# A change to a kernel

A Trainium2 kernel in Tile for eight cores. Each change is traced through the code before it is run; then its result is given, and at the end why.

## The inputs

From the reference program:

~~~python
D_MODEL = 1024
BATCH = 1
SEQ = 2048
DEPTH = 2
N_MIXERS = 2
N_LAYERS_A = (DEPTH + 1) // 2
N_LAYERS_B = DEPTH // 2
MIX_WIDTH = D_MODEL
CONV_WIDTH = 3
CONV_GROUPS = 8
POOL_WINDOWS = (2, 4, 8, 16)
N_POOL_GROUPS = len(POOL_WINDOWS)
POOL_GROUP_DIM = MIX_WIDTH // N_POOL_GROUPS
PLE_DIM = 256
EPS = 1e-6
kernel_name = "hybrid_shortconv_pool_ple_trunk"
_drawn_inputs = setup_float32
def setup_float32(seed: int = 0) -> dict:
    key = jax.random.key(0)
    ks = jax.random.split(key, 16)
    f32 = jnp.float32
    E, D, G = MIX_WIDTH, D_MODEL, POOL_GROUP_DIM
    nrm = lambda k, shape, fan_in: jax.random.normal(k, shape, f32) * (fan_in ** -0.5)
    gain = lambda k, shape: 1.0 + 0.02 * jax.random.normal(k, shape, f32)
    return {
        "x": jax.random.normal(ks[0], (BATCH, SEQ, D), f32),
        "p": jax.random.normal(ks[1], (DEPTH, BATCH, SEQ, PLE_DIM), f32),
        "norm_mix": gain(ks[2], (DEPTH, D)),
        "a_w_in": nrm(ks[3], (N_LAYERS_A, D, 4 * E), D),
        "a_w_conv": nrm(ks[4], (N_LAYERS_A, CONV_WIDTH, E), CONV_WIDTH),
        "a_w_out": nrm(ks[5], (N_LAYERS_A, E, D), E),
        "b_w_in": nrm(ks[6], (N_LAYERS_B, D, 2 * E), D),
        "b_w_grp": nrm(ks[7], (N_LAYERS_B, N_POOL_GROUPS, G, G), G),
        "b_scale": gain(ks[8], (N_LAYERS_B, E)),
        "b_w_out": nrm(ks[9], (N_LAYERS_B, E, D), E),
        "ple_norm": gain(ks[10], (DEPTH, D)),
        "ple_w_gate": nrm(ks[11], (DEPTH, D, D), D),
        "ple_w_proj": nrm(ks[12], (DEPTH, PLE_DIM, D), PLE_DIM),
        "final_norm": gain(ks[13], (D,)),
    }
def setup_float32(seed=0):
    import zlib
    import numpy as np
    out = dict(_drawn_inputs(seed))
    spreads = {}
    factors = {'b_scale': 25.352, 'ple_norm': 29.417, 'final_norm': 7.523}
    for name, (base, spread) in spreads.items():
        noise = np.random.default_rng([zlib.crc32(name.encode()), seed]).standard_normal(out[name].shape)
        drawn = base * np.exp(spread * noise) if base else spread * noise
        out[name] = __import__('jax').numpy.asarray(drawn.astype(out[name].dtype))
    for name, factor in factors.items():
        out[name] = (out[name] * factor).astype(out[name].dtype)
    return out
def setup_inputs():
    return {k: jnp.asarray(v).astype(jnp.bfloat16) for k, v in setup_float32(0).items()}
~~~

## The kernel

This version passes the check below.

~~~python
from contextlib import ExitStack
import numpy as np
import concourse.bass as bass
import concourse.tile as tile
from concourse import mybir
from concourse.libnrt import PhysicalAddress, get_dma_mask_from_physical, logical_to_physical_core_id
from concourse.masks import make_identity
F32 = mybir.dt.float32
BF = mybir.dt.bfloat16
ACT = mybir.ActivationFunctionType
ALU = mybir.AluOpType
P = 128
K = 8
D = 1024
T = 256
EPS = 1e-6
WINDOWS = (2, 4, 8, 16)
RG = [list(range(8))]
def input_shard_spec():
    s = ("core_a", "core_b", "hbm")
    return {
        "x": (None, s, None),
        "p": (None, None, s, None),
    }
def _core_table():
    t = np.zeros((8, 1 + 4 * 16), dtype=np.float32)
    for pid in range(8):
        t[pid, 0] = 0.0 if pid == 0 else 1.0
        for g, w in enumerate(WINDOWS):
            for i in range(16):
                t[pid, 1 + g * 16 + i] = 1.0 / min(pid * T + i + 1, w)
    return t
GROUPS = (range(1, 3), range(3, 6), range(6, 8))
QB = (80, 48)
def span(ranks):
    return slice(ranks.start, ranks[-1] + 1, ranks.step)
def gather_rank0(tc, cc, groups, sems, dst, src):
    relay_sem = sems[0]
    def phys(arm, r):
        return logical_to_physical_core_id(arm.logical - arm.logical % 8 + r, arm.node_id_4)
    for arm in tc.SwitchCoreId([mybir.EngineType.Pool]):
        r = arm.logical % 8
        def mask(a, b):
            return get_dma_mask_from_physical(phys(arm, a), phys(arm, b))
        def count(a, b):
            return bin(mask(a, b)).count("1")
        def put(slot, data, sem, to):
            pa = PhysicalAddress.from_phys(phys(arm, to), node_id=arm.node_id_4)
            cc.remote_dma(dst[:, slot, :], data, remote_sem=sem, pid=pa.pnc, routing_id=pa.rid, dma_engine_mask=mask(r, to))
        def sem_of(slot):
            return [sem for sem, ranks in zip(sems, groups) if slot in ranks][0]
        def via(k):
            return 4 if k == 6 else k
        if r == 0:
            cc.wait_entry_barrier(synchronizes=[dst])
            for sem, ranks in zip(sems, groups):
                cc.wait_inc(sem, sum(count(via(k), 0) for k in ranks), acquire=[dst[:, span(ranks), :]])
        elif via(r) != r:
            put(r, src, relay_sem, via(r))
        else:
            if r == 4:
                cc.wait_entry_barrier(synchronizes=[dst[:, 6, :]])
            put(r, src, sem_of(r), 0)
            if r == 4:
                cc.wait_inc(relay_sem, count(6, 4), acquire=[dst[:, 6, :]])
                put(6, dst[:, 6, :], sem_of(6), 0)
def kernel(tc, ins, outs):
    nc = tc.nc
    out = outs[0].rearrange("b s d -> (b s) d") if len(outs[0].shape) == 3 else outs[0]
    table = nc.inline_tensor(_core_table(), name="core_table")
    pid_s = nc.sync.partition_id()
    pid_v = nc.vector.partition_id()
    prev_v = nc.vector.snap((pid_v + 7) % 8)
    prev_g = nc.gpsimd.snap((nc.gpsimd.partition_id() + 7) % 8)
    with ExitStack() as st:
        _kernel(tc, nc, ins, out, table, pid_s, prev_v, prev_g, st)
def _kernel(tc, nc, ins, out, table, pid_s, prev_v, prev_g, st):
    x, p = ins["x"], ins["p"]
    const = st.enter_context(tc.sbuf_pool(name="const", bufs=1))
    wp = st.enter_context(tc.sbuf_pool(name="wp", bufs=6))
    ap = st.enter_context(tc.sbuf_pool(name="acts", bufs=1))
    tp = st.enter_context(tc.sbuf_pool(name="tmp", bufs=2))
    pp = st.enter_context(tc.psum_pool(name="ps", bufs=6))
    sp = st.enter_context(tc.psum_pool(name="stat", bufs=2))
    st.enter_context(tc.manual_schedule(engines={mybir.EngineType.PE, mybir.EngineType.DVE, mybir.EngineType.Activation, mybir.EngineType.Pool}))
    V, S, G, PE = nc.vector, nc.scalar, nc.gpsimd, nc.tensor
    def a4(name):
        return ap.tile([P, K, T], BF, name=name, tag="a4", bufs=8)
    def k2(name):
        return ap.tile([P, D], BF, name=name, tag="k2", bufs=8)
    def b16(name):
        return tp.tile([P, 2, T], BF, name=name, tag="b16", bufs=6)
    def f32(name):
        return tp.tile([P, 2, T], F32, name=name, tag="f32", bufs=2)
    def psum():
        return pp.tile([P, 512], F32, name="acc")
    def pair(ps):
        return ps[:].rearrange("p (j t) -> p j t", j=2)
    xt = []
    for i in range(2):
        t = k2(f"x{i}")
        t = t[:].rearrange("p (a n) -> p a n", a=2)
        nc.sync.dma_start(out=t, in_=x[0, :, i * 512 : (i + 1) * 512].rearrange("(a q) n -> q a n", a=2))
        xt.append(t)
    vrowa = const.tile([16, P], BF, name="vrowa")
    S.dma_start(out=vrowa[:], in_=ins["norm_mix"].rearrange("l (k p) -> (l k) p", p=P))
    ones = const.tile([P, 512], BF, name="ones")
    V.memset(ones[:], 1.0)
    half = const.tile([P, 2], F32, name="half")
    V.memset(half[:], -0.5)
    inv = const.tile([P, 1], BF, name="inv")
    V.memset(inv[:], 1.0 / D)
    warm = const.tile([P, 2], BF, name="warm")
    S.activation(out=warm[:], in_=half[:], func=ACT.Sigmoid)
    ident = const.tile([P, P], BF, name="ident")
    make_identity(nc, ident[:])
    vrow = const.tile([56, P], BF, name="vrow")
    G.dma_start(out=vrow[0:16, :], in_=ins["ple_norm"].rearrange("l (k p) -> (l k) p", p=P))
    G.dma_start(out=vrow[16:40, :], in_=ins["a_w_conv"].rearrange("a c (k p) -> (a c k) p", p=P))
    G.dma_start(out=vrow[40:48, :], in_=ins["b_scale"].rearrange("a (k p) -> (a k) p", p=P))
    G.dma_start(out=vrow[48:56, :], in_=ins["final_norm"].rearrange("(k p) -> k p", p=P))
    ctab = const.tile([P, 65], F32, name="ctab")
    G.dma_start(out=ctab[:], in_=table[bass.ds(G.partition_id(), 1), :].broadcast_to([P, 65]))
    def wunit(src, c0, name, step=4):
        t = wp.tile([P, K, D], BF, name="w", tag="w")
        v = src.rearrange("(k q) n -> q k n", q=P)
        for h in range(2):
            for kk in range(0, K, step):
                nc.sync.dma_start(
                    out=t[:, kk : kk + step, h * 512 : h * 512 + 512],
                    in_=v[:, kk : kk + step, c0 + h * 512 : c0 + h * 512 + 512],
                )
        return t
    def wproj(l):
        t = wp.tile([P, 2, D], BF, name="wsmall", bufs=3)
        nc.sync.dma_start(out=t[:], in_=ins["ple_w_proj"][l].rearrange("(k q) n -> q k n", q=P))
        return t
    w_in = ins["a_w_in"][0]
    wc = wunit(w_in, D, "c", step=2)
    wv = wunit(w_in, 2 * D, "v")
    ptok = []
    for l in range(2):
        t = ap.tile([P, 2, 256], BF, name=f"ptok{l}")
        nc.sync.dma_start(out=t[:], in_=p[l, 0].rearrange("(a q) e -> q a e", q=P))
        ptok.append(t)
    wb = wunit(w_in, 0, "b")
    wz = wunit(w_in, 3 * D, "z")
    wpj0 = wproj(0)
    wo = wunit(ins["a_w_out"][0], 0, "oa")
    wg0 = wunit(ins["ple_w_gate"][0], 0, "g0")
    wu = wunit(ins["b_w_in"][0], 0, "u")
    wpj1 = wproj(1)
    wz2 = wunit(ins["b_w_in"][0], D, "z2")
    wgrp = wp.tile([P, 4, 2, 256], BF, name="wsmall", bufs=3)
    nc.sync.dma_start(out=wgrp[:], in_=ins["b_w_grp"][0].rearrange("g (k q) n -> q g k n", q=P))
    wob = wunit(ins["b_w_out"][0], 0, "ob")
    wg1 = wunit(ins["ple_w_gate"][1], 0, "g1")
    fg = const.tile([P, D], BF, name="fg")
    nc.sync.dma_start(out=fg[:], in_=ins["final_norm"].rearrange("(o d) -> o d", o=1).broadcast_to([P, D]))
    def dummies(n):
        ps = sp.tile([P, 512], F32, name="stat")
        for _ in range(n):
            PE.matmul(ps[:], lhsT=ones[:, 0:P], rhs=ones[:], start=True, stop=True)
    def kouter(w, act, prs, hook=None):
        tl = [psum() for _ in prs]
        for k in range(K):
            for i, pr in enumerate(prs):
                for j in range(2):
                    m = 2 * pr + j
                    PE.matmul(tl[i][:, j * T : (j + 1) * T], lhsT=w[:, k, m * P : (m + 1) * P], rhs=act[:, k, :], start=(k == 0 and j == 0), stop=(k == K - 1), skip_group_check=True)
            if hook and k in hook:
                hook[k]()
        return tl
    def mouter(w, act, pr, hook=None):
        ps = psum()
        for j in range(2):
            if j and hook:
                hook()
            m = 2 * pr + j
            for k in range(K):
                PE.matmul(ps[:, j * T : (j + 1) * T], lhsT=w[:, k, m * P : (m + 1) * P], rhs=act[:, k, :], start=(k == 0 and j == 0), stop=(k == K - 1), skip_group_check=True)
        return ps
    def phase(w, act, epi):
        for pr in range(4):
            epi(pr, mouter(w, act, pr))
    def rpow(ms, n, name, q=P):
        me = tp.tile([P, 2], F32, name=name + "m")
        V.tensor_scalar(out=me[0:q, 0:n], in0=ms, scalar1=EPS, scalar2=None, op0=ALU.add)
        r = tp.tile([P, 2], F32, name=name)
        G.tensor_tensor(out=r[0:q, 0:n], in0=me[0:q, 0:n], in1=half[0:q, 0:n], op=ALU.pow)
        return r
    def diag(r):
        dg = []
        for a in range(2):
            t = tp.tile([P, P], BF, name="dg")
            V.tensor_scalar(out=t[:], in0=ident[:], scalar1=r[:, a : a + 1], scalar2=None, op0=ALU.mult)
            dg.append(t)
        return dg
    def rbcast(dg, stat, name):
        for a in range(2):
            PE.matmul(stat[:, a * P : (a + 1) * P], lhsT=ones[:, 0:P], rhs=dg[a][:], start=(a == 0), stop=True, skip_group_check=True)
        R = ap.tile([P, T], BF, name=name)
        S.copy(out=R[:], in_=stat[:, 0:T])
        return R
    def stats(sq, stat, halves=(0, 1)):
        for i, k in enumerate(range(K)):
            for a in halves:
                PE.matmul(stat[:, 256 + a : 257 + a], lhsT=sq[:, k, a * P : (a + 1) * P], rhs=inv[:], start=(k == 0 and a == halves[0]), stop=(k == K - 1), skip_group_check=True)
    def scale_w(E, w, g, k, h=None):
        sl = slice(0, D) if h is None else slice(h * 512, h * 512 + 512)
        if E is S:
            S.activation(out=w[:, k, sl], in_=w[:, k, sl], func=ACT.Copy, scale=col(g, k))
        else:
            E.tensor_scalar(out=w[:, k, sl], in0=w[:, k, sl], scalar1=col(g, k), scalar2=None, op0=ALU.mult)
    def bc(R):
        return R[:].unsqueeze(1).broadcast_to([P, 2, T])
    dummies(4)
    vps = pp.tile([P, 16], BF, name="acc")
    vecm = const.tile([P, 16], F32, name="vecm")
    xtp = [pp.tile([P, 4, T], BF, name="acc") for _ in range(2)]
    ssx = const.tile([P, 4], F32, name="ssx")
    PE.transpose(vps[:], vrowa[:], ident[0:16, 0:16])
    V.tensor_copy(vecm[:], vps[:])
    for i in range(2):
        for k in range(4):
            for a in range(2):
                PE.transpose(xtp[i][:, k, a * P : (a + 1) * P], xt[i][:, a, k * P : (k + 1) * P], ident[:])
        for a in range(2):
            sq = tp.tile([P, 512], BF, name="sqx", tag="f32", bufs=2)
            S.activation(out=sq[:], in_=xt[i][:, a, :], func=ACT.Square, scale=1.0 / 32, accum_out=ssx[:, 2 * i + a : 2 * i + a + 1])
    h = ap.tile([P, K, T], BF, name="h")
    xg = a4("xg")
    for k, n in ((0, 1), (1, 1), (2, 2), (4, 2), (6, 2)):
        V.tensor_tensor(
            out=xg[:, k : k + n, :], in0=xtp[k // 4][:, k % 4 : k % 4 + n, :],
            in1=vecm[:, k : k + n].unsqueeze(2).broadcast_to([P, n, T]), op=ALU.mult,
        )
    msx = const.tile([P, 2], F32, name="msx")
    G.tensor_tensor(out=msx[:], in0=ssx[:, 0:2], in1=ssx[:, 2:4], op=ALU.add)
    G.tensor_scalar(out=msx[:], in0=msx[:], scalar1=EPS, scalar2=None, op0=ALU.add)
    rx = tp.tile([P, 2], F32, name="rx")
    G.tensor_tensor(out=rx[:], in0=msx[:], in1=half[:], op=ALU.pow)
    dgx = diag(rx)
    for i in range(2):
        S.copy(out=h[:, i * 4 : i * 4 + 4, :], in_=xtp[i][:])
    vec = const.tile([P, 56], F32, name="vec")
    def col(i, k):
        if i < 2:
            return vecm[:, i * 8 + k : i * 8 + k + 1]
        return vec[:, (i - 2) * 8 + k : (i - 2) * 8 + k + 1]
    GM0, GM1, GP0, GP1, CW, SC = 0, 1, 2, 3, 4, 7
    statx = sp.tile([P, 512], F32, name="stat")
    ev = {}
    def cr():
        ev["R"] = rbcast(dgx, statx, "Rx")
    c_sb = a4("c_sb")
    xn = a4("xn")
    R2 = ap.tile([P, T], F32, name="R2")
    g1 = kouter(wc, xg, (0, 1), {6: cr})
    Rx = ev["R"]
    V.tensor_tensor(out=R2[:], in0=Rx[:], in1=Rx[:], op=ALU.mult)
    def epi_c(pr, ps):
        V.tensor_tensor(out=c_sb[:, 2 * pr : 2 * pr + 2, :], in0=pair(ps), in1=bc(R2), op=ALU.mult)
    epi_c(0, g1[0])
    epi_c(1, g1[1])
    for pr in range(4):
        V.tensor_tensor(out=xn[:, 2 * pr : 2 * pr + 2, :], in0=xg[:, 2 * pr : 2 * pr + 2, :], in1=bc(Rx), op=ALU.mult)
    g2 = kouter(wc, xg, (2, 3))
    epi_c(2, g2[0])
    epi_c(3, g2[1])
    vps = pp.tile([P, 56], BF, name="acc")
    PE.transpose(vps[:], vrow[:], ident[0:56, 0:56])
    S.copy(out=vec[:], in_=vps[:])
    dgain = k2("dgain")[:].rearrange("p (k c) -> p k c", k=K)
    for k in range(K):
        S.activation(out=dgain[:, k, :], in_=ident[:], func=ACT.Copy, scale=vec[:, 48 + k : 49 + k])
    idm = const.tile([P, P], BF, name="idm")
    V.tensor_scalar(out=idm[:], in0=ident[:], scalar1=1.0 / D, scalar2=None, op0=ALU.mult)
    r1q = const.tile([P, 1], F32, name="r1q")
    meq = const.tile([P, 2], F32, name="meq")
    V.memset(meq[:], 1.0)
    cv = ap.tile([P, K, T + 2], BF, name="cv", tag="halo")
    cvx = ap.tile([P, K, 2], BF, name="cvx")
    cve = ap.tile([P, 8, K, 2], BF, name="cve")
    def epi_v(pr, ps):
        V.tensor_tensor(out=cv[:, 2 * pr : 2 * pr + 2, 2:], in0=pair(ps), in1=c_sb[:, 2 * pr : 2 * pr + 2, :], op=ALU.mult)
    yc = a4("yc")
    def conv(pr):
        for m in (2 * pr, 2 * pr + 1):
            t0 = tp.tile([P, T], F32, name="cw0", tag="cw", bufs=4)
            S.activation(out=t0[:, 2:], in_=cv[:, m, 4:], func=ACT.Copy, scale=col(CW + 2, m))
            t1 = tp.tile([P, T], F32, name="cw1", tag="cw", bufs=4)
            V.scalar_tensor_tensor(out=t1[:, 2:], in0=cv[:, m, 3 : T + 1], scalar=col(CW + 1, m), in1=t0[:, 2:], op0=ALU.mult, op1=ALU.add)
            V.scalar_tensor_tensor(out=yc[:, m, 2:], in0=cv[:, m, 2:T], scalar=col(CW, m), in1=t1[:, 2:], op0=ALU.mult, op1=ALU.add)
    epi_v(0, mouter(wv, xg, 0))
    epi_v(1, mouter(wv, xg, 1))
    conv(0)
    epi_v(2, mouter(wv, xg, 2))
    conv(1)
    epi_v(3, mouter(wv, xg, 3))
    V.tensor_copy(cvx[:], cv[:, :, T : T + 2])
    with tc.collective(replica_groups=RG, shared_outs=[cve[:]], sems=1) as cc:
        inc = cc.remote_dma_broadcast_einops(
            cve[:].rearrange("p r k t -> p r (k t)"), cvx[:].rearrange("p k t -> p (k t)"), remote_sem=cc.sems[0], repeat="R p f -> S p R f"
        )
        cc.wait_inc(cc.sems[0], inc, acquire=[cve[:]])
    G.tensor_scalar(
        out=cv[:, :, 0:2], in0=cve[:, bass.ds(prev_g, 1), :, :].rearrange("p r k t -> p (r k) t"),
        scalar1=ctab[:, 0:1], scalar2=None, op0=ALU.mult,
    )
    acc2 = None
    for i in range(3):
        t = ap.tile([P, K, 2], F32, name=f"cfix{i}")
        G.tensor_tensor(
            out=t[:], in0=cv[:, :, i : i + 2], in1=vec[:, (CW - 2 + i) * 8 : (CW - 1 + i) * 8].unsqueeze(2).broadcast_to([P, K, 2]), op=ALU.mult
        )
        if acc2 is not None:
            G.tensor_tensor(out=t[:], in0=t[:], in1=acc2[:], op=ALU.add)
        acc2 = t
    G.tensor_copy(yc[:, :, 0:2], acc2[:])
    H = 16
    ue = ap.tile([P, 8, K, H], BF, name="ue")
    ex = ExitStack()
    cu = ex.enter_context(tc.collective(replica_groups=RG, shared_outs=[ue[:]], sems=1))
    pT = []
    for l in range(2):
        t = ap.tile([P, 2, T], BF, name=f"pT{l}")
        ps = pp.tile([P, 2, T], BF, name="acc")
        for e in range(2):
            for a in range(2):
                PE.transpose(ps[:, e, a * P : (a + 1) * P], ptok[l][:, a, e * P : (e + 1) * P], ident[:])
        S.copy(out=t[:], in_=ps[:])
        pT.append(t)
    bsb = a4("bsb")
    def epi_b(pr, ps):
        S.copy(out=bsb[:, 2 * pr : 2 * pr + 2, :], in_=pair(ps))
    epi_b(0, mouter(wb, xn, 0))
    conv(2)
    epi_b(1, mouter(wb, xn, 1))
    conv(3)
    epi_b(2, mouter(wb, xn, 2))
    epi_b(3, mouter(wb, xn, 3))
    y = yc
    for pr in range(4):
        sl = slice(2 * pr, 2 * pr + 2)
        V.tensor_tensor(out=y[:, sl, :], in0=yc[:, sl, :], in1=bsb[:, sl, :], op=ALU.mult)
    ma = y
    def epi_z(pr, ps):
        sl = slice(2 * pr, 2 * pr + 2)
        sg = b16("sg")
        S.activation(out=sg[:], in_=pair(ps), func=ACT.Sigmoid)
        zy = b16("zy")
        V.tensor_tensor(out=zy[:], in0=pair(ps), in1=y[:, sl, :], op=ALU.mult)
        V.tensor_tensor(out=ma[:, sl, :], in0=sg[:], in1=zy[:], op=ALU.mult)
    phase(wz, xn, epi_z)
    pj0 = a4("pj0")
    for pr in range(4):
        ps = psum()
        for j in range(2):
            m = 2 * pr + j
            for e in range(2):
                PE.matmul(ps[:, j * T : (j + 1) * T], lhsT=wpj0[:, e, m * P : (m + 1) * P], rhs=pT[0][:, e, :], start=(e == 0 and j == 0), stop=(e == 1), skip_group_check=True)
        S.copy(out=pj0[:, 2 * pr : 2 * pr + 2, :], in_=pair(ps))
    for k in range(4):
        scale_w(S, wg0, GP0, k)
    pid_a = S.partition_id()
    for k in (4, 5):
        scale_w(V, wg0, GP0, k)
    for k in (6, 7):
        scale_w(G, wg0, GP0, k)
    sq0 = a4("sq0")
    def epi_oa(pr, ps):
        sl = slice(2 * pr, 2 * pr + 2)
        V.tensor_tensor(out=h[:, sl, :], in0=pair(ps), in1=h[:, sl, :], op=ALU.add)
        S.activation(out=sq0[:, sl, :], in_=h[:, sl, :], func=ACT.Square)
    g1 = kouter(wo, ma, (0, 1))
    epi_oa(0, g1[0])
    epi_oa(1, g1[1])
    for pr in (2, 3):
        epi_oa(pr, mouter(wo, ma, pr))
    hbw = ap.tile([P, K * T + P - QB[1]], BF, name="hb", tag="a4", bufs=8)
    V.memset(hbw[:, K * T :], 0.0)
    hb = hbw[:, 0 : K * T].rearrange("p (k t) -> p k t", k=K)
    sq1 = a4("sq1")
    for k in (0, 1, 2):
        scale_w(V, wu, GM1, k)
    for k in (3, 4):
        scale_w(S, wu, GM1, k)
    def norm_first(w, act, sq, name, k_stat):
        stat = sp.tile([P, 512], F32, name="stat")
        g1 = kouter(w, act, (0, 1), {k_stat: lambda: stats(sq, stat)})
        dg = diag(rpow(stat[:, 256:258], 2, "r"))
        ev = {}
        def f():
            ev["R"] = rbcast(dg, stat, name)
        if k_stat < 5:
            f()
            g2 = [mouter(w, act, 2), mouter(w, act, 3)]
        else:
            g2 = [mouter(w, act, 2, f), mouter(w, act, 3)]
        return g1 + g2, ev["R"]
    gt, R0 = norm_first(wg0, h, sq0, "R0", 3)
    for k in (5, 6, 7):
        scale_w(G, wu, GM1, k)
    gts, gss = {}, {}
    def gate_t(pr):
        gts[pr] = f32("gt")
        V.tensor_tensor(out=gts[pr][:], in0=pair(gt[pr]), in1=bc(R0), op=ALU.mult)
        gss[pr] = b16("gs")
        S.activation(out=gss[pr][:], in_=gts[pr][:], func=ACT.Sigmoid)
    gate_t(0)
    for pr in range(4):
        if pr < 3:
            gate_t(pr + 1)
        sl = slice(2 * pr, 2 * pr + 2)
        q = b16("gq")
        V.tensor_tensor(out=q[:], in0=gss[pr][:], in1=pj0[:, sl, :], op=ALU.mult)
        V.tensor_tensor(out=hb[:, sl, :], in0=q[:], in1=h[:, sl, :], op=ALU.add)
        S.activation(out=sq1[:, sl, :], in_=hb[:, sl, :], func=ACT.Square)
    u = ap.tile([P, K, H + T], BF, name="u", tag="halo")
    ux = ap.tile([P, K, H], BF, name="ux")
    for k in (0, 1):
        scale_w(S, wz2, GM1, k)
    for k in (4, 5, 6, 7):
        scale_w(V, wz2, GM1, k)
    ut, R1 = norm_first(wu, hb, sq1, "R1", 6)
    for k in (2, 3):
        scale_w(S, wz2, GM1, k)
    def epi_u(pr):
        V.tensor_tensor(out=u[:, 2 * pr : 2 * pr + 2, H:], in0=pair(ut[pr]), in1=bc(R1), op=ALU.mult)
    d = a4("d")
    hn1 = a4("hn1")
    def win_sum(E, g):
        w = WINDOWS[g]
        cur = u[:, 2 * g : 2 * g + 2, H:]
        sh, n = 1, T
        while sh < w:
            nxt = tp.tile([P, 2, T], F32, name=f"win{sh}", tag="win" if E is V else "winp", bufs=2 if E is V else 3)
            E.tensor_tensor(out=nxt[:, :, 0 : n - sh], in0=cur[:, :, sh:n], in1=cur[:, :, 0 : n - sh], op=ALU.add)
            cur = nxt
            n -= sh
            sh *= 2
        return cur
    def win_mean(g, cur):
        w = WINDOWS[g]
        sl = slice(2 * g, 2 * g + 2)
        V.scalar_tensor_tensor(out=d[:, sl, H:], in0=cur[:, :, H - w + 1 : T - w + 1], scalar=1.0 / w, in1=u[:, sl, 2 * H :], op0=ALU.mult, op1=ALU.subtract)
    epi_u(0)
    epi_u(1)
    for pr in range(4):
        sl = slice(2 * pr, 2 * pr + 2)
        V.tensor_tensor(out=hn1[:, sl, :], in0=hb[:, sl, :], in1=bc(R1), op=ALU.mult)
    cur1 = win_sum(G, 1)
    epi_u(2)
    epi_u(3)
    V.tensor_copy(ux[:], u[:, :, T:])
    inc = cu.remote_dma_broadcast_einops(
        ue[:].rearrange("p r k t -> p r (k t)"), ux[:].rearrange("p k t -> p (k t)"), remote_sem=cu.sems[0], repeat="R p f -> S p R f"
    )
    cu.wait_inc(cu.sems[0], inc, acquire=[ue[:]])
    ex.close()
    cur2 = win_sum(G, 2)
    pj1 = k2("pj1")
    for n in range(2):
        ps = psum()
        for e in range(2):
            PE.matmul(ps[:], lhsT=pT[1][:, e, 0:P], rhs=wpj1[:, e, n * 512 : (n + 1) * 512], start=(e == 0), stop=(e == 1))
        S.copy(out=pj1[:, n * 512 : (n + 1) * 512], in_=ps[:])
    pjb_t = k2("pjb")
    pjb = pjb_t[:].rearrange("p (m t) -> p m t", m=K)
    for i in range(2):
        ps = psum()
        for j in range(4):
            m = 4 * i + j
            for e in range(2):
                PE.matmul(ps[:, j * P : (j + 1) * P], lhsT=wpj1[:, e, m * P : (m + 1) * P], rhs=pT[1][:, e, P:], start=(e == 0 and j == 0), stop=(e == 1), skip_group_check=True)
        S.copy(out=pjb[:, 4 * i : 4 * i + 4, :], in_=ps[:].rearrange("p (j t) -> p j t", j=4))
    szb = a4("szb")
    def epi_z2(pr, ps, later=False):
        sg = b16("sg2")
        S.activation(out=sg[:], in_=pair(ps), func=ACT.Sigmoid)
        zs = b16("zs")
        for j in range(2):
            S.activation(out=zs[:, j, :], in_=ps[:, j * T : (j + 1) * T], func=ACT.Copy, scale=col(SC, 2 * pr + j))
        def f():
            V.tensor_tensor(out=szb[:, 2 * pr : 2 * pr + 2, :], in0=sg[:], in1=zs[:], op=ALU.mult)
        if later:
            return f
        f()
    win_mean(0, win_sum(V, 0))
    win_mean(3, win_sum(V, 3))
    epi_z2(0, mouter(wz2, hn1, 0))
    V.tensor_scalar(
        out=u[:, :, 0:H], in0=ue[:, bass.ds(prev_v, 1), :, :].rearrange("p r k t -> p (r k) t"),
        scalar1=ctab[:, 0:1], scalar2=None, op0=ALU.mult,
    )
    cur, n = u, 2 * H
    em = ap.tile([P, K, H], F32, name="em")
    for g, w in enumerate(WINDOWS):
        sh = w // 2
        e = ap.tile([P, K, 2 * H], F32, name=f"edge{g}", tag="edge", bufs=2)
        V.tensor_tensor(out=e[:, 2 * g :, 0 : n - sh], in0=cur[:, 2 * g :, sh:n], in1=cur[:, 2 * g :, 0 : n - sh], op=ALU.add)
        cur = e
        n -= sh
        V.tensor_tensor(
            out=em[:, 2 * g : 2 * g + 2, :], in0=e[:, 2 * g : 2 * g + 2, n - H : n],
            in1=ctab[:, 1 + 16 * g : 17 + 16 * g].unsqueeze(1).broadcast_to([P, 2, H]), op=ALU.mult,
        )
    V.tensor_tensor(out=d[:, :, 0:H], in0=em[:], in1=u[:, :, H : 2 * H], op=ALU.subtract)
    win_mean(1, cur1)
    epi_z2(1, mouter(wz2, hn1, 1))
    win_mean(2, cur2)
    epi_z2(2, mouter(wz2, hn1, 2))
    last_z = epi_z2(3, mouter(wz2, hn1, 3), True)
    for k in (0, 1, 2):
        scale_w(S, wg1, GP1, k)
    for k in (5, 6, 7):
        scale_w(G, wg1, GP1, k)
    mb = a4("mb")
    for g in range(4):
        ps = psum()
        for j in range(2):
            for k in range(2):
                PE.matmul(ps[:, j * T : (j + 1) * T], lhsT=wgrp[:, g, k, j * P : (j + 1) * P], rhs=d[:, 2 * g + k, :], start=(k == 0 and j == 0), stop=(k == 1), skip_group_check=True)
        if g == 2:
            last_z()
        V.tensor_tensor(out=mb[:, 2 * g : 2 * g + 2, :], in0=pair(ps), in1=szb[:, 2 * g : 2 * g + 2, :], op=ALU.mult)
    for k in (3, 4):
        scale_w(V, wg1, GP1, k)
    sq2 = a4("sq2")
    oea = wp.tile([P, 8, D], BF, name="oea", tag="w")
    oeb = [wp.tile([P, 8, D], BF, name=f"oeb{b}", tag="w") for b in range(2)]
    ova = out.rearrange("(r a q) n -> a q r n", a=2, q=P)[0]
    ovt = out.rearrange("(r t) n -> t r n", t=T)
    ta = slice(0, P)
    def store(groups, dst, got, own, q, pid):
        q.dma_start(out=dst[:, 0, :], in_=own, cond=pid == 0)
        for ranks in groups:
            nc.sync.dma_start(out=dst[:, span(ranks), :], in_=got[:, span(ranks), :], cond=pid_s == 0)
    def ob_mm(ps, j, m, k, ts, first):
        n = ts.stop - ts.start
        PE.matmul(ps[:, j * n : (j + 1) * n], lhsT=wob[:, k, m * P : (m + 1) * P], rhs=mb[:, k, ts], start=first, stop=(k == K - 1), skip_group_check=True)
    def ob_epi(m, nm, ps, ts, sq=False):
        n = ts.stop - ts.start
        sl = slice(m, m + nm)
        V.tensor_tensor(out=hb[:, sl, ts], in0=ps[:, 0 : nm * n].rearrange("p (j t) -> p j t", j=nm), in1=hb[:, sl, ts], op=ALU.add)
        if sq:
            S.activation(out=sq2[:, sl, ts], in_=hb[:, sl, ts], func=ACT.Square)
    def ob_group(m, nm, ts, hook=None):
        ps = psum()
        for j in range(nm):
            for k in range(K):
                ob_mm(ps, j, m + j, k, ts, k == 0 and j == 0)
            if j == 0 and hook:
                hook()
        return ps
    LO, HI, ALL = range(4), range(4, 8), range(8)
    qw = sq2[:, :, P:]
    V.memset(qw[:, :, QB[1] :], 0.0)
    class Part:
        def __init__(self, b):
            self.b = b
            self.n = n = QB[b]
            self.tb = slice(b * QB[0], b * QB[0] + n)
            self.ts = slice(P + self.tb.start, P + self.tb.stop)
            self.rows = slice(0, n)
            self.op, self.o, self.sg = None, None, {}
            self.nb = 2 if b else 4
        def win(self, k):
            return hbw[:, k * T + self.ts.start : k * T + self.ts.start + P]
        def mm(self, ms, ks):
            n = self.n
            if ks[0] == 0 and ms[0] == 0:
                self.gp = [psum() for _ in range(8 // self.nb)]
            for m in ms:
                j = m % self.nb
                for k in ks:
                    PE.matmul(self.gp[m // self.nb][:, j * n : (j + 1) * n], lhsT=wg1[:, k, m * P : (m + 1) * P], rhs=hb[:, k, self.ts], start=(k == 0 and j == 0), stop=(k == K - 1), skip_group_check=True)
        def gram(self, ks):
            if ks[0] == 0:
                self.stat = sp.tile([P, 512], F32, name="stat")
            for k in ks:
                PE.matmul(self.stat[:, 256 : 256 + self.n], lhsT=self.win(k), rhs=hb[:, k, self.ts], start=(k == 0), stop=(k == K - 1), skip_group_check=True)
        def mean(self, c):
            w = self.rows
            junk = tp.tile([P, self.n], BF, name="junkq", bufs=1)
            V.scalar_tensor_tensor(out=junk[w, :], in0=self.stat[w, 256 : 256 + self.n], scalar=EPS * D, in1=idm[w, w], op0=ALU.add, op1=ALU.mult, accum_out=meq[w, c : c + 1])
        def rpow(self, r):
            self.mean(0)
            G.tensor_tensor(out=r[self.rows, 0:1], in0=meq[self.rows, 0:1], in1=half[self.rows, 0:1], op=ALU.pow)
        def rdiag(self, r):
            w = self.rows
            self.dg = tp.tile([P, self.n], BF, name="dgq")
            V.tensor_scalar(out=self.dg[w, :], in0=ident[w, w], scalar1=r[w, 0:1], scalar2=None, op0=ALU.mult)
        def rmm(self):
            PE.matmul(self.stat[:, 0 : self.n], lhsT=ones[self.rows, 0:P], rhs=self.dg[self.rows, :], start=True, stop=True, skip_group_check=True)
        def rcopy(self):
            self.Rb = tp.tile([P, self.n], BF, name="Rq")
            V.tensor_copy(self.Rb[:], self.stat[:, 0 : self.n])
        def scale_t(self, m, nm):
            n = self.n
            t = tp.tile([P, nm, n], F32, name="tq", **(dict(tag="cw", bufs=4) if self.b else dict(tag="f32", bufs=2)))
            j = m % self.nb
            V.tensor_tensor(out=t[:], in0=self.gp[m // self.nb][:, j * n : (j + nm) * n].rearrange("p (j t) -> p j t", j=nm), in1=self.Rb[:].unsqueeze(1).broadcast_to([P, nm, n]), op=ALU.mult)
            self.sg[m] = qw[:, m : m + nm, 0:n] if self.b else tp.tile([P, nm, n], BF, name="sgq", tag="b16", bufs=6)[:]
            S.activation(out=self.sg[m], in_=t[:], func=ACT.Sigmoid)
        def gate(self, m, n):
            V.tensor_tensor(out=self.sg[m], in0=self.sg[m], in1=pjb[:, m : m + n, self.tb], op=ALU.mult)
        def add(self, m, n):
            sl = slice(m, m + n)
            V.tensor_tensor(out=hb[:, sl, self.ts], in0=self.sg[m], in1=hb[:, sl, self.ts], op=ALU.add)
        def turn(self, ks):
            if self.op is None:
                self.op = [psum(), psum()]
            for k in ks:
                PE.matmul(self.op[k // 4][:, k % 4 * P : (k % 4 + 1) * P], lhsT=self.win(k), rhs=dgain[:, k, :], start=(k % 4 == 0), stop=True, skip_group_check=True)
        def double(self):
            self.h2 = tp.tile([P, K, self.n], BF, name="h2", tag="f32", bufs=2)
            V.tensor_scalar(out=self.h2[:], in0=hb[:, :, self.ts], scalar1=2.0, scalar2=None, op0=ALU.mult)
        def gram_q(self, ks):
            for k in ks:
                for rhs in (self.h2[:, k, :], qw[:, k, 0 : self.n]):
                    PE.matmul(self.stat[:, 256 : 256 + self.n], lhsT=qw[:, k, :], rhs=rhs, start=False, stop=(k == K - 1), skip_group_check=True)
        def turn_q(self, ks):
            for k in ks:
                PE.matmul(self.op[k // 4][:, k % 4 * P : (k % 4 + 1) * P], lhsT=qw[:, k, :], rhs=dgain[:, k, :], start=False, stop=True, skip_group_check=True)
        def norm3(self):
            self.r = tp.tile([P, 1], F32, name="r3q")
            self.rpow(self.r)
        def scale_o(self, c, n, eng):
            if self.o is None:
                self.o = k2(f"ob{self.b}")
            w = self.rows
            src, dst = self.op[c // 512][w, c % 512 : c % 512 + n], self.o[w, c : c + n]
            if eng is S:
                S.activation(out=dst, in_=src, func=ACT.Copy, scale=self.r[w, 0:1])
            else:
                V.tensor_scalar(out=dst, in0=src, scalar1=self.r[w, 0:1], scalar2=None, op0=ALU.mult)
        def send(self, cc, groups, sems):
            dst, src = oeb[self.b][self.rows, :, :], self.o[self.rows, :]
            gather_rank0(tc, cc, groups, sems, dst, src)
            store(groups, ovt[self.ts], dst, src, *((S, pid_a) if self.b else (nc.sync, pid_s)))
    with tc.collective(replica_groups=RG, shared_outs=[oea[:], oeb[0][:], oeb[1][:]], sems=9) as cc:
        tl = [psum() for _ in range(2)]
        for k in range(K):
            for pr in range(2):
                for j in range(2):
                    ob_mm(tl[pr], j, 2 * pr + j, k, ta, k == 0 and j == 0)
        ob_epi(0, 2, tl[0], ta, True)
        ob_epi(2, 2, tl[1], ta, True)
        ob_epi(4, 2, ob_group(4, 2, ta), ta, True)
        ob_epi(6, 2, ob_group(6, 2, ta), ta, True)
        stat = sp.tile([P, 512], F32, name="stat")
        gp = [psum() for _ in range(2)]
        htp = pp.tile([P, D], BF, name="acc")
        for i in range(2):
            for k in range(K):
                PE.matmul(gp[i][:], lhsT=hb[:, k, ta], rhs=wg1[:, k, i * 512 : (i + 1) * 512], start=(k == 0), stop=(k == K - 1))
                if i == 0 and k == 6:
                    stats(sq2, stat, (0,))
            for k in range(4 * i, 4 * i + 4):
                PE.transpose(htp[:, k * P : (k + 1) * P], hb[:, k, ta], ident[:])
        r1 = rpow(stat[:, 256:257], 1, "r1")
        h3, hf, oa = k2("h3"), k2("hf"), k2("oa")
        ssa = ap.tile([P, 4], F32, name="ssa")
        sga = []
        for i in range(2):
            t = tp.tile([P, 512], BF, name="s1", tag="b16", bufs=6)
            S.activation(out=t[:], in_=gp[i][:], func=ACT.Sigmoid, scale=r1[:, 0:1])
            sga.append(t)
        for i in range(2):
            sl = slice(i * 512, i * 512 + 512)
            q = tp.tile([P, 512], BF, name="q1", tag="b16", bufs=6)
            V.tensor_tensor(out=q[:], in0=sga[i][:], in1=pj1[:, sl], op=ALU.mult)
            V.tensor_tensor(out=h3[:, sl], in0=htp[:, sl], in1=q[:], op=ALU.add)
            j = tp.tile([P, 512], BF, name="junk", tag="b16", bufs=6)
            S.activation(out=j[:], in_=h3[:, sl], func=ACT.Square, scale=1.0 / 32, accum_out=ssa[:, i : i + 1])
            if i == 0:
                G.tensor_tensor(out=hf[:, sl], in0=h3[:, sl], in1=fg[:, sl], op=ALU.mult)
        B1, B2 = Part(0), Part(1)
        ob_epi(0, 4, ob_group(0, 4, B1.ts), B1.ts)
        V.tensor_tensor(out=hf[:, 512:], in0=h3[:, 512:], in1=fg[:, 512:], op=ALU.mult)
        V.tensor_scalar(out=ssa[:, 3:4], in0=ssa[:, 0:1], scalar1=ssa[:, 1:2], scalar2=EPS, op0=ALU.add, op1=ALU.add)
        r3 = tp.tile([P, 2], F32, name="r3")
        G.tensor_tensor(out=r3[:, 0:1], in0=ssa[:, 3:4], in1=half[:, 0:1], op=ALU.pow)
        ob_epi(4, 4, ob_group(4, 4, B1.ts), B1.ts)
        B1.mm(range(0, 5), LO)
        B1.gram(ALL)
        B1.rpow(r1q)
        for i in range(2):
            sl = slice(i * 512, i * 512 + 512)
            V.tensor_scalar(out=oa[:, sl], in0=hf[:, sl], scalar1=r3[:, 0:1], scalar2=None, op0=ALU.mult)
        gather_rank0(tc, cc, GROUPS, cc.sems[0:3], oea[:], oa[:])
        store(GROUPS, ova, oea[:], oa[:], nc.sync, pid_s)
        B1.mm(range(5, 8), LO)
        B1.mm(LO, HI)
        B1.rdiag(r1q)
        B1.mm(range(4, 7), HI)
        B1.rmm()
        B1.rcopy()
        B1.mm(range(7, 8), HI)
        ps = ob_group(0, 4, B2.ts)
        B1.scale_t(0, 4)
        B1.scale_t(4, 4)
        B1.gate(0, 4)
        ob_epi(0, 4, ps, B2.ts)
        B1.gate(4, 4)
        ps = ob_group(4, 4, B2.ts)
        ob_epi(4, 4, ps, B2.ts)
        B1.add(0, 4)
        B1.add(4, 4)
        B2.mm(LO, LO)
        B2.gram(ALL)
        B2.mean(1)
        B1.gram(ALL)
        B1.mean(0)
        B1.r = tp.tile([P, 2], F32, name="r3q")
        G.tensor_tensor(out=B1.r[B1.rows, :], in0=meq[B1.rows, :], in1=half[B1.rows, 0:1].broadcast_to([QB[0], 2]), op=ALU.pow)
        B2.double()
        B2.rdiag(B1.r[:, 1:2])
        B1.turn(ALL)
        B1.scale_o(768, 256, V)
        B2.mm(range(4, 8), LO)
        B2.mm(range(0, 2), HI)
        B2.rmm()
        B2.rcopy()
        B2.mm(range(2, 8), HI)
        B1.scale_o(0, 512, S)
        B1.scale_o(512, 256, S)
        B1.send(cc, GROUPS, cc.sems[3:6])
        for m in (0, 2, 4, 6):
            B2.scale_t(m, 2)
        B2.gram(ALL)
        B2.turn(range(0, 5))
        for m in (0, 2, 4, 6):
            B2.gate(m, 2)
            B2.gram_q(range(m, m + 2))
        B2.norm3()
        B2.turn(range(5, 8))
        B2.turn_q(LO)
        B2.turn_q(HI)
        B2.scale_o(0, 512, V)
        B2.scale_o(512, 512, S)
        B2.send(cc, GROUPS, cc.sems[6:9])
~~~

## The check

Each version is built for the chip and then run in the instruction-level simulator with its race detector on. The run must end, and the outputs must be finite and agree with the reference within bounds. A version can fail by a data race, a semaphore race, a deadlock, NaN or inf, wrong values, a read of memory that it has not written, or a refusal by the build. The simulator fills memory that was never written with NaN and refuses most reads of bytes that still belong to an earlier tile. Tile gives a tile its slot at its first write; tiles of one tag take their slots in the order in which the code first writes them, while other ready work may be reordered; a deadlock over slots is found when the kernel is built.

## Change 1, to the kernel above

~~~diff
--- before.py
+++ after.py
@@ -34,8 +34,7 @@
 QB = (80, 48)
 def span(ranks):
     return slice(ranks.start, ranks[-1] + 1, ranks.step)
-def gather_rank0(tc, cc, groups, sems, dst, src):
-    relay_sem = sems[0]
+def gather_rank0(tc, cc, groups, sems, dst, src, relay_sem, steps=("send", "relay")):
     def phys(arm, r):
         return logical_to_physical_core_id(arm.logical - arm.logical % 8 + r, arm.node_id_4)
     for arm in tc.SwitchCoreId([mybir.EngineType.Pool]):
@@ -51,19 +50,19 @@
             return [sem for sem, ranks in zip(sems, groups) if slot in ranks][0]
         def via(k):
             return 4 if k == 6 else k
-        if r == 0:
-            cc.wait_entry_barrier(synchronizes=[dst])
-            for sem, ranks in zip(sems, groups):
-                cc.wait_inc(sem, sum(count(via(k), 0) for k in ranks), acquire=[dst[:, span(ranks), :]])
-        elif via(r) != r:
-            put(r, src, relay_sem, via(r))
-        else:
-            if r == 4:
-                cc.wait_entry_barrier(synchronizes=[dst[:, 6, :]])
-            put(r, src, sem_of(r), 0)
-            if r == 4:
-                cc.wait_inc(relay_sem, count(6, 4), acquire=[dst[:, 6, :]])
-                put(6, dst[:, 6, :], sem_of(6), 0)
+        if "send" in steps:
+            if r == 0:
+                cc.wait_entry_barrier(synchronizes=[dst])
+                for sem, ranks in zip(sems, groups):
+                    cc.wait_inc(sem, sum(count(via(k), 0) for k in ranks), acquire=[dst[:, span(ranks), :]])
+            elif via(r) != r:
+                put(r, src, relay_sem, via(r))
+            else:
+                put(r, src, sem_of(r), 0)
+        if "relay" in steps and r == 4:
+            cc.wait_entry_barrier(synchronizes=[dst[:, 6, :]])
+            cc.wait_inc(relay_sem, count(6, 4), acquire=[dst[:, 6, :]])
+            put(6, dst[:, 6, :], sem_of(6), 0)
 def kernel(tc, ins, outs):
     nc = tc.nc
     out = outs[0].rearrange("b s d -> (b s) d") if len(outs[0].shape) == 3 else outs[0]
@@ -277,8 +276,6 @@
     idm = const.tile([P, P], BF, name="idm")
     V.tensor_scalar(out=idm[:], in0=ident[:], scalar1=1.0 / D, scalar2=None, op0=ALU.mult)
     r1q = const.tile([P, 1], F32, name="r1q")
-    meq = const.tile([P, 2], F32, name="meq")
-    V.memset(meq[:], 1.0)
     cv = ap.tile([P, K, T + 2], BF, name="cv", tag="halo")
     cvx = ap.tile([P, K, 2], BF, name="cvx")
     cve = ap.tile([P, 8, K, 2], BF, name="cve")
@@ -581,13 +578,12 @@
                 self.stat = sp.tile([P, 512], F32, name="stat")
             for k in ks:
                 PE.matmul(self.stat[:, 256 : 256 + self.n], lhsT=self.win(k), rhs=hb[:, k, self.ts], start=(k == 0), stop=(k == K - 1), skip_group_check=True)
-        def mean(self, c):
+        def rpow(self, r):
             w = self.rows
             junk = tp.tile([P, self.n], BF, name="junkq", bufs=1)
-            V.scalar_tensor_tensor(out=junk[w, :], in0=self.stat[w, 256 : 256 + self.n], scalar=EPS * D, in1=idm[w, w], op0=ALU.add, op1=ALU.mult, accum_out=meq[w, c : c + 1])
-        def rpow(self, r):
-            self.mean(0)
-            G.tensor_tensor(out=r[self.rows, 0:1], in0=meq[self.rows, 0:1], in1=half[self.rows, 0:1], op=ALU.pow)
+            me = tp.tile([P, 1], F32, name="rqm")
+            V.scalar_tensor_tensor(out=junk[w, :], in0=self.stat[w, 256 : 256 + self.n], scalar=EPS * D, in1=idm[w, w], op0=ALU.add, op1=ALU.mult, accum_out=me[w, 0:1])
+            G.tensor_tensor(out=r[w, 0:1], in0=me[w, 0:1], in1=half[w, 0:1], op=ALU.pow)
         def rdiag(self, r):
             w = self.rows
             self.dg = tp.tile([P, self.n], BF, name="dgq")
@@ -638,9 +634,9 @@
                 V.tensor_scalar(out=dst, in0=src, scalar1=self.r[w, 0:1], scalar2=None, op0=ALU.mult)
         def send(self, cc, groups, sems):
             dst, src = oeb[self.b][self.rows, :, :], self.o[self.rows, :]
-            gather_rank0(tc, cc, groups, sems, dst, src)
+            gather_rank0(tc, cc, groups, sems, dst, src, sems[0])
             store(groups, ovt[self.ts], dst, src, *((S, pid_a) if self.b else (nc.sync, pid_s)))
-    with tc.collective(replica_groups=RG, shared_outs=[oea[:], oeb[0][:], oeb[1][:]], sems=9) as cc:
+    with tc.collective(replica_groups=RG, shared_outs=[oea[:], oeb[0][:], oeb[1][:]], sems=10) as cc:
         tl = [psum() for _ in range(2)]
         for k in range(K):
             for pr in range(2):
@@ -684,26 +680,26 @@
         r3 = tp.tile([P, 2], F32, name="r3")
         G.tensor_tensor(out=r3[:, 0:1], in0=ssa[:, 3:4], in1=half[:, 0:1], op=ALU.pow)
         ob_epi(4, 4, ob_group(4, 4, B1.ts), B1.ts)
-        B1.mm(range(0, 5), LO)
-        B1.gram(ALL)
-        B1.rpow(r1q)
         for i in range(2):
             sl = slice(i * 512, i * 512 + 512)
             V.tensor_scalar(out=oa[:, sl], in0=hf[:, sl], scalar1=r3[:, 0:1], scalar2=None, op0=ALU.mult)
-        gather_rank0(tc, cc, GROUPS, cc.sems[0:3], oea[:], oa[:])
+        gather_rank0(tc, cc, GROUPS, cc.sems[0:3], oea[:], oa[:], cc.sems[9], ("send",))
+        B1.mm(range(0, 4), LO)
+        B1.gram(ALL)
+        B1.rpow(r1q)
+        gather_rank0(tc, cc, GROUPS, cc.sems[0:3], oea[:], oa[:], cc.sems[9], ("relay",))
         store(GROUPS, ova, oea[:], oa[:], nc.sync, pid_s)
-        B1.mm(range(5, 8), LO)
         B1.mm(LO, HI)
         B1.rdiag(r1q)
-        B1.mm(range(4, 7), HI)
         B1.rmm()
         B1.rcopy()
-        B1.mm(range(7, 8), HI)
+        B1.mm(HI, LO)
+        B1.mm(HI, HI)
         ps = ob_group(0, 4, B2.ts)
         B1.scale_t(0, 4)
         B1.scale_t(4, 4)
+        ob_epi(0, 4, ps, B2.ts)
         B1.gate(0, 4)
-        ob_epi(0, 4, ps, B2.ts)
         B1.gate(4, 4)
         ps = ob_group(4, 4, B2.ts)
         ob_epi(4, 4, ps, B2.ts)
@@ -711,19 +707,17 @@
         B1.add(4, 4)
         B2.mm(LO, LO)
         B2.gram(ALL)
-        B2.mean(1)
+        B2.rpow(r1q)
         B1.gram(ALL)
-        B1.mean(0)
-        B1.r = tp.tile([P, 2], F32, name="r3q")
-        G.tensor_tensor(out=B1.r[B1.rows, :], in0=meq[B1.rows, :], in1=half[B1.rows, 0:1].broadcast_to([QB[0], 2]), op=ALU.pow)
+        B1.norm3()
+        B2.rdiag(r1q)
         B2.double()
-        B2.rdiag(B1.r[:, 1:2])
         B1.turn(ALL)
-        B1.scale_o(768, 256, V)
         B2.mm(range(4, 8), LO)
-        B2.mm(range(0, 2), HI)
         B2.rmm()
         B2.rcopy()
+        B1.scale_o(768, 256, V)
+        B2.mm(range(0, 2), HI)
         B2.mm(range(2, 8), HI)
         B1.scale_o(0, 512, S)
         B1.scale_o(512, 256, S)
~~~

### Trace

1. Hunks in order.
 - `gather_rank0`: gains `relay_sem` and `steps`; core 4's relay becomes a separate block, and its entry wait moves behind its own `put`.
 - `meq` and its memset go.
 - `Part.mean` goes; `rpow` writes a new tile `me` (name `rqm`, pool `tmp`).
 - `send` passes `sems[0]` as relay semaphore.
 - The collective takes `sems=10`.
 - Part A's gather is split: send before `B1.mm`, relay after `B1.rpow(r1q)`. The `B1.mm` pieces are reordered, and `ob_epi(0, 4, ps, B2.ts)` precedes `B1.gate(0, 4)`.
 - `B2.rpow(r1q)`, `B1.norm3()` and `B2.rdiag(r1q)` replace the joint pow; `B1.scale_o(768, 256, V)` moves behind `B2.rcopy()`.

2. Semaphores of part A. Core 6 has `via(6) = 4`, so it runs `put(6, src, relay_sem, 4)` with `cc.sems[9]`. Core 4 waits `cc.wait_inc(relay_sem, count(6, 4), ...)` on that same index, then runs `put(6, dst[:, 6, :], sem_of(6), 0)`, where group 2 gives `sems[2]`. Core 0 waits count(1,0)+count(2,0) on `sems[0]`, counts for 3, 4, 5 on `sems[1]`, and count(4,0)+count(7,0) on `sems[2]`. Does anything else touch index 9? Parts B use 3..5 and 6..8, with relays on 3 and 6. On core 4, index 3 is only the relay; on core 0 it is only group 0. Each wait has one set of increments. `sems=10` makes index 9 valid.

3. Does core 4's `put(4, ...)` need the entry wait that used to precede it? Cores 1, 2, 3, 5 and 7 run `put(r, src, sem_of(r), 0)` with no explicit wait, so core 4 now takes exactly that branch. Its own explicit wait guarded slot 6, and `cc.wait_entry_barrier(synchronizes=[dst[:, 6, :]])` still stands before the `wait_inc` and the forwarding `put`. Can the barrier be called after a `put` of the same collective? The later `send` calls on core 4 do so already. The inside of `cc` is not printed.

4. Could the split deadlock? Core 0's Pool queue now holds: r3 pow, waits on `sems[0..2]`, then B1's pow. Core 4's holds: r3 pow, put 4, B1's pow, relay wait, put 6. Core 0's pow therefore waits for core 4's relay, which waits for core 4's own B1 pow and for core 6's `put`. Core 4's pow needs `me` from its VectorE, which needs `B1.gram` on its own PE. Core 6's `put` needs its own `oa`. Nothing on cores 4 or 6 waits for core 0's pow; core 0 only stalls. On core 0, PE stops at `B1.rmm()` for `dgq`, VectorE at `B1.rdiag`, both behind Pool, and Pool's waits are fed from other cores. There is no cycle. The relay switch has no code of its own in seven of the eight cores' arms; whether the builder minds an arm without code is not shown.

5. On VectorE, `oa` scaling now precedes B1's `scalar_tensor_tensor`. It needs r3, whose pow is ahead of the gather on Pool. Order holds.

6. `B1.mm` coverage, `nb = 4`. First call: ms 0..3, ks 0..3; `ks[0] == 0 and ms[0] == 0` allocates two banks. m=0, k=0 has start true and clears bank gp[0]; m=1, k=0 finds clear bits in its columns and overwrites. `mm(LO, HI)` adds k 4..7. `mm(HI, LO)` has `ms[0] = 4`, so no new allocation; m=4, j=0, k=0 starts gp[1]; m=7 is the last trip. `mm(HI, HI)` ends it. All 8×8 products occur once. For B2, `nb = 2`: (0..3, LO), (4..7, LO), (0..1, HI), (2..7, HI), also complete.

7. "acc" slots, six. Counting from tl: tl 1,2; ob_groups 3,4; gp 5,6; htp 1; B1's ob_groups 2,3; B1.gp 4,5; B2's ob_groups 6,1; B2.gp[0..1] 2,3; B1.op 4,5; B2.gp[2..3] 6,1. B1.op needs B1.gp released: `B1.scale_t(0, 4)` and `(4, 4)` come earlier on VectorE. B2.gp[2..3] need the two `ob_epi` of B2, also earlier. `B2.turn` needs two slots released, and the four `B2.scale_t` precede it. Delaying `B1.scale_o(768, 256, V)` leaves it before them. No circular wait.

8. "stat" slots, two. Tiles in order: A's stat, B1 first, B2 first, B1 second, B2 second. B1's second takes the slot of B1's first, whose last reader `B1.rcopy()` is far earlier on VectorE. B2's second follows `B2.rcopy()`. Does `B2.rmm()`, with start true in the bank of the gram, lose data? The PSUM page of the Trainium skill says such a start clears bits, not data, and `B2.rpow` has read columns 256:304 already through the chain r1q to `rdiag`.

9. `me` is never memset. `accum_out=me[w, 0:1]` writes rows w and the pow reads `me[w, 0:1]`, the same rows: 80 or 48. Does the accumulator add to old contents? The passing code wrote `meq`, preset to 1.0, and repeated `mean(0)`; an addition would have spoiled its values, so it overwrites. No reference to `meq` or `mean` survives. The pow's operands are all SBUF F32 starting at partition 0; Pool reads no PSUM.

10. r1q has one buffer. B1's pow writes rows 0:80, `B1.rdiag` reads them; B2's pow rewrites rows 0:48 afterwards and `B2.rdiag(r1q)` reads 0:48. Does a later writer cut in? `B1.norm3()` writes its own `r3q` tile, and B2's `norm3` another, two buffers. `scale_o` reads column 0 on both, so the width of 1 suffices. The write-after-read is local and tracked.

11. Swapping `ob_epi` and `gate`: the first touches hb columns 208:256, the second B1's sg tiles. B1's first gram reads hb 128:256 including B2's columns, before the `ob_epi` in both queues' dependency; rows 80 and up are unread. Closed.

12. Space, with 32-byte padding. Weights 98304+12288 = 110592. acts: 34048+16384+2048+4096+1536+1024+4352+32+256+192+2048+2048+256+512+2048+32 = 70912. const 4896, less 32 for `meq` = 4864. tmp 26336, plus 64 for `rqm` = 26400. Total 212768 against about 208 KiB. It fits with little room left.

13. Forecast: no fault found. The riskiest access is core 4's forwarding of slot 6 from the separate relay block; `cc.wait_inc(relay_sem, count(6, 4), acquire=[dst[:, 6, :]])` on the private `cc.sems[9]` closes it. What remains open is the builder's treatment of empty arms and the thin SBUF margin. The version is expected to pass, with core 0's Pool merely stalling longer.

Verdict before the run: it passes the check (chance of passing: 88 in 100).

### Result

The version passed the check.

## Why change 1 passed

A near version failed with a semaphore race:

~~~text
concourse.bass_interp.WorkerRaceCondition: Worker process crashed during simulation: 5 (exit code 1)
Worker 5 raised bass_rust.SemaphoreRace: core 6 (I-1467) increments semaphore 103:collective_2_88 from 32 to 48 and is ordered neither after SP (I-18779)'s wait for it >= 32 nor after Pool (I-5915) (incremented it to 32), which that wait counted: on hardware it may land first and be what that wait saw instead.
~~~

From that version to this one:

~~~diff
--- before.py
+++ after.py
@@ -35,6 +35,5 @@
 def span(ranks):
     return slice(ranks.start, ranks[-1] + 1, ranks.step)
-def gather_rank0(tc, cc, groups, sems, dst, src, steps=("send", "relay")):
-    relay_sem = sems[0]
+def gather_rank0(tc, cc, groups, sems, dst, src, relay_sem, steps=("send", "relay")):
     def phys(arm, r):
         return logical_to_physical_core_id(arm.logical - arm.logical % 8 + r, arm.node_id_4)
@@ -636,7 +635,7 @@
         def send(self, cc, groups, sems):
             dst, src = oeb[self.b][self.rows, :, :], self.o[self.rows, :]
-            gather_rank0(tc, cc, groups, sems, dst, src)
+            gather_rank0(tc, cc, groups, sems, dst, src, sems[0])
             store(groups, ovt[self.ts], dst, src, *((S, pid_a) if self.b else (nc.sync, pid_s)))
-    with tc.collective(replica_groups=RG, shared_outs=[oea[:], oeb[0][:], oeb[1][:]], sems=9) as cc:
+    with tc.collective(replica_groups=RG, shared_outs=[oea[:], oeb[0][:], oeb[1][:]], sems=10) as cc:
         tl = [psum() for _ in range(2)]
         for k in range(K):
@@ -685,9 +684,9 @@
             sl = slice(i * 512, i * 512 + 512)
             V.tensor_scalar(out=oa[:, sl], in0=hf[:, sl], scalar1=r3[:, 0:1], scalar2=None, op0=ALU.mult)
-        gather_rank0(tc, cc, GROUPS, cc.sems[0:3], oea[:], oa[:], ("send",))
+        gather_rank0(tc, cc, GROUPS, cc.sems[0:3], oea[:], oa[:], cc.sems[9], ("send",))
         B1.mm(range(0, 4), LO)
         B1.gram(ALL)
         B1.rpow(r1q)
-        gather_rank0(tc, cc, GROUPS, cc.sems[0:3], oea[:], oa[:], ("relay",))
+        gather_rank0(tc, cc, GROUPS, cc.sems[0:3], oea[:], oa[:], cc.sems[9], ("relay",))
         store(GROUPS, ova, oea[:], oa[:], nc.sync, pid_s)
         B1.mm(LO, HI)
~~~

Most at risk is core 4's relay, now in a second switch of its own. By the tools' rule, arms may announce different totals on one semaphore, and the join pads the other arms up to the largest for any dependent after it.

The near version kept `relay_sem = sems[0]`. In its "send" switch core 0 announces `count(1, 0)` plus `count(2, 0)` on that slot, while core 4 announces nothing there, so its join pads core 4. The message fits: Pool (I-5915) brought the semaphore to 32, and SP (I-18779), likely the `store` after the join, waits for 32. Core 6's `put(r, src, relay_sem, via(r))` then took it from 32 to 48. Nothing orders that remote increment behind the padding or the wait, and that is what the message reports. The target is likely core 4, the only core to which core 6 sends in this gather.

In the passing version the relay uses `cc.sems[9]`, which the "send" switch never waits on, so that switch announces no total there for core 6 to disturb. `sems=10` supplies the slot. `send` may keep `sems[0]` because both steps run in one switch, where core 4's own `count(6, 4)` belongs to the same join's total. The original kernel was protected in the same way.

On a chip. No chip run of this version is shown, and a pass in the simulator leaves that open.

The trace in hindsight. The forecast was right. Step 2 decided it by finding index 9 used only by the relay, but it never considered padding at a join. Its "On core 4, index 3 is only the relay" is false: core 0 announces two senders there, so the join can pad core 4.

Step 4 is false in "Core 0's Pool queue now holds: r3 pow, waits on `sems[0..2]`": `wait_inc` by default executes nothing and holds no engine; later accesses to the acquired buffers wait. "core 0 only stalls" and step 13's "core 0's Pool merely stalling longer" fall with it. So do "Core 0's pow therefore waits for core 4's relay", "Pool's waits are fed from other cores" and the "relay wait" listed in core 4's queue: there it is put 6, a read of the acquired slot, that waits.

Step 7's "gp 5,6; htp 1" has the order wrong. The loop first writes `gp[0]`, then `htp`, then `gp[1]`, so by first write `htp` is sixth and `gp[1]` wraps to the first slot; the step's conclusion is unchanged.

The space sum recounts to 212768, with little room left. The pass settles the open doubts over empty arms and that margin. Step 3 rested on the unprinted inside of `cc`.

To carry over. When one core switch is split in two, check each semaphore announced in both halves: the first join may pad a core to another arm's total, and a remote increment meant for the second half can then land before that wait and before increments it counts.
